# A change to a kernel

A Trainium2 kernel in raw Bass. Each change is traced through the code before it is run; then its result is given, and at the end why.

## The inputs

From the reference program:

~~~python
D_MODEL = 1024
BATCH = 1
SEQ = 512
DEPTH = 2
DEC_BATCH = 8
DEC_SEQ = 16
PAST_LEN = 1024
CHUNK = 64
N_EVEN = (DEPTH + 1) // 2
N_ODD = DEPTH // 2
H_A = 4
DK_A = 64
DV_A = 128
R_A = 16
GATE_NORM_A = 16.0
A_QK = H_A * DK_A
A_V = H_A * DV_A
H_B = 8
D_B = 64
B_W = H_B * D_B
BAND_CHUNKS = 8
WIN_B = BAND_CHUNKS * CHUNK
MAX_REL = 128
H_C = 16
D_C = 64
C_W = H_C * D_C
Q_BLOCK = 128
FOX_BIAS_INIT = 2.0
D_FF = 2816
EPS = 1e-6
E_IN = 2 * A_QK + 2 * A_V + R_A + 3 * B_W
O_IN = 3 * C_W + H_C
kernel_name = "hybrid_streaming_gla_band_fox_macaron"
_drawn_inputs = setup_inputs
def setup_inputs(seed: int = 0) -> dict:
    key = jax.random.key(seed)
    ks = iter(jax.random.split(key, 32))
    def nrm(shape, scale):
        return jax.random.normal(next(ks), shape, jnp.float32) * scale
    lb = min(WIN_B, PAST_LEN)
    return {
        "x_prompt": nrm((BATCH, SEQ, D_MODEL), 1.0),
        "x_sample": nrm((DEC_BATCH, DEC_SEQ, D_MODEL), 1.0),
        "state_gla": nrm((N_EVEN, DEC_BATCH, H_A, DK_A, DV_A), 0.5),
        "cache_band_k": nrm((N_EVEN, DEC_BATCH, lb, H_B, D_B), 1.0),
        "cache_band_v": nrm((N_EVEN, DEC_BATCH, lb, H_B, D_B), 1.0),
        "cache_fox_k": nrm((N_ODD, DEC_BATCH, PAST_LEN, H_C, D_C), 1.0),
        "cache_fox_v": nrm((N_ODD, DEC_BATCH, PAST_LEN, H_C, D_C), 1.0),
        "cache_fox_logf": jax.nn.log_sigmoid(FOX_BIAS_INIT + nrm((N_ODD, DEC_BATCH, PAST_LEN, H_C), 1.0)),
        "norm_g": 1.0 + nrm((DEPTH, 3, D_MODEL), 0.05),
        "ffn_w_gu": nrm((DEPTH, 2, D_MODEL, 2 * D_FF), D_MODEL ** -0.5),
        "ffn_w_down": nrm((DEPTH, 2, D_FF, D_MODEL), D_FF ** -0.5),
        "even_w_in": nrm((N_EVEN, D_MODEL, E_IN), D_MODEL ** -0.5),
        "gla_w_alpha_up": nrm((N_EVEN, R_A, A_QK), R_A ** -0.5),
        "gla_b_alpha": nrm((N_EVEN, A_QK), 0.1),
        "gla_norm_g": 1.0 + nrm((N_EVEN, DV_A), 0.05),
        "band_rel_bias": nrm((N_EVEN, H_B, 2 * MAX_REL + 1), 0.5),
        "even_w_out": nrm((N_EVEN, A_V + B_W, D_MODEL), (A_V + B_W) ** -0.5),
        "odd_w_in": nrm((N_ODD, D_MODEL, O_IN), D_MODEL ** -0.5),
        "fox_b_f": FOX_BIAS_INIT + nrm((N_ODD, H_C), 0.1),
        "odd_w_out": nrm((N_ODD, C_W, D_MODEL), C_W ** -0.5),
        "final_norm_g": 1.0 + nrm((D_MODEL,), 0.05),
    }
def setup_inputs(seed=0):
    import zlib
    import numpy as np
    out = dict(_drawn_inputs(seed))
    spreads = {}
    factors = {}
    for name, (base, spread) in spreads.items():
        noise = np.random.default_rng([zlib.crc32(name.encode()), seed]).standard_normal(out[name].shape)
        drawn = base * np.exp(spread * noise) if base else spread * noise
        out[name] = __import__('jax').numpy.asarray(drawn.astype(out[name].dtype))
    for name, factor in factors.items():
        out[name] = (out[name] * factor).astype(out[name].dtype)
    return out
~~~

## The kernel

This version passes the check below. Parts that the changes do not touch are left out, as marked.

~~~python
import numpy as np
import concourse.bass as bass
from concourse import mybir
from contextlib import ExitStack
F32 = mybir.dt.float32
F32R = mybir.dt.float32r
BF16 = mybir.dt.bfloat16
I32 = mybir.dt.int32
ALU = mybir.AluOpType
ACT = mybir.ActivationFunctionType
P = 128
D_MODEL, SEQ, DEC_BATCH, DEC_SEQ, PAST = 1024, 512, 8, 16, 1024
T = SEQ + DEC_BATCH * DEC_SEQ
TT = T // P
# ... lines 15 to 17 left out
FF_A = 12
FF_B = D_FF // P - FF_A
CHUNK, WIN = 64, 512
H_A, DK, DV = 4, 64, 128
# ... lines 22 to 49 left out
def trunk_program(nc, ins, outs):
# ... lines 51 to 62 left out
    def place(name, shape, dt, at):
        return nc.alloc_sbuf_tensor_at(name, shape, dt, offset=at)
# ... lines 65 to 84 left out
    ident = const("ident", [P, P])
    ones = const("ones", [P, P])
    mean_model = const("mean_model", [P, 1])
    mean_head = const("mean_head", [P, 1])
    gains = const("gains", [P, (NORMS + 1) * KT])
    keep16 = const("keep16", [P, P])
# ... lines 91 to 96 left out
    rs = [const(f"rs{i}", [P, 20]) for i in range(4)]
# ... lines 98 to 108 left out
    keep64 = const("keep64", [P, P])
    own_rows = const("own_rows", [P, DEC_BATCH])
    w_alpha = const("w_alpha", [R_A + 1, H_A * DK])
    head_gain = const("head_gain", [P, 1])
    chunk_last = const("chunk_last", [P, 2, 16])
    at_e = (c_at[0] + 63) // 64 * 64
    end = nc.sbuf_usable_end
    tile_b = T * 4
    inv_rms = place("inv_rms", [P, T], F32, at_e + 7 * tile_b)
    qa = place("qa", [P, 2, T], F32, at_h)
    ka = place("ka", [P, 2, T], F32, at_h + 2 * tile_b)
    ag = place("ag", [P, 4, T], F32, at_h + 4 * tile_b)
    va = place("va", [P, TT, 512], F32, at_h + 8 * tile_b)
    qb = place("qb", [P, 4, T], F32, at_h + 12 * tile_b)
    kb = place("kb", [P, 4, T], F32, at_h + 16 * tile_b)
    vb = place("vb", [P, TT, 512], F32, at_h + 20 * tile_b)
    ls_tmp = place("ls_tmp", [P, TT * 256], F32, at_g)
    decay = place("decay", [P, 2, T], F32, at_g)
    o_head = place("o_head", [P, H_A, T], F32, at_g)
# ... lines 128 to 137 stand in the diff
    att = place("att", [P, TT, 512], F32, at_xn)
    k_own = place("k_own", [P, DEC_BATCH, 256], F32, at_xn + 10240)
    s_hist = place("s_hist", [P, 9, 2, P], F32, at_xn + 18432)
    k_tok = place("k_tok", [P, TT, 256], F32, at_g + 2 * tile_b)
    s_dec = place("s_dec", [P, DEC_BATCH, 2, P], F32, at_xn + 32768)
    RING = 5
    kv_ring = [place(f"kv_ring{r}", [P, 4, 512], F32, at_w + r * SLAB * 4) for r in range(RING)]
    p_s = place("p_s", [P, 2, 2, SEQ], F32, at_w + RING * SLAB * 4)
    def attention_tiles(tag, at_prompt, at_sample, cols):
        t = {}
        t["p_bias"] = place(tag + "_p_bias", [P, 2, 2, SEQ], F32, at_prompt)
        t["p_pt"] = place(tag + "_p_pt", [P, 2, 2, SEQ], F32, at_prompt + 8192)
        t["s_pt"] = place(tag + "_s_pt", [P, cols], F32, at_prompt + 16384)
        assert at_prompt + 16384 + cols * 4 <= end
        t["s_s"] = [place(f"{tag}_s_s{u}", [P, cols], F32, at_sample + u * cols * 4) for u in range(2)]
# ... lines 153 to 156 left out
    band_tiles = attention_tiles("band", at_e, at_g, WIN + P)
    fox_tiles = attention_tiles("fox", at_dead, at_g, PAST + P)
    qc = place("qc", [P, KT, T], F32, at_hid[1])
    kc = place("kc", [P, KT, T], F32, at_hid[1] + KT * tile_b)
    vc = place("vc", [P, TT, D_MODEL], F32, at_hid[1] + 2 * KT * tile_b)
    clf = place("clf", [P, 8, P], F32, at_e)
    after_w = place("after_w", [P, 1024], F32, at_e + 4096)
    c_after = place("c_after", [P, 1024], F32, at_e + 8192)
    upto_w = place("upto_w", [P, SEQ], F32, at_e + 12288)
    lf_tok = place("lf_tok", [P, TT, H_C], F32, at_e + 14336)
    logit = place("logit", [H_C, T], F32, at_g)
    lf = place("lf", [H_C, T], F32, at_g + tile_b)
    lf_tmp = place("lf_tmp", [H_C, T], F32, at_g + 2 * tile_b)
    neg_f = place("neg_f", [H_C, T], F32, at_g + 3 * tile_b)
    ps = ctx.enter_context(nc.psum_tensor("ps", [P, 8, 512], F32))
    def unit_ap(u):
        return ps[:, 2 * u:2 * u + 2, 0:HALF]
    def flat(bank, n, cols):
        return ps[:, bank:bank + n, :].rearrange("p b c -> p (b c)")[:, 0:cols]
# ... lines 176 to 198 left out
    rs_step, diag_done = sem("rs_step"), sem("diag_done")
# ... lines 200 to 208 left out
    def load_slabs(sp, ph, kind, first, count, n0, fresh=0, given=0):
# ... lines 210 to 213 left out
        for s in range(given, fresh):
            src, width = slab_src(ph, kind, first + s)
            sp.dma_start(w_raw[:, (n0 + s) % 2, 0:width], src).then_inc(raw_loaded[(n0 + s) % 2], 16)
        with sp.Fori(fresh // 2, count // 2) as i:
            for u in range(2):
                one(first + 2 * i + u, n0 + 2 * i + u, (n0 + u) % 2)
# ... lines 220 to 224 left out
    def hi_next(i, step, u, n0, units_before, cols=SLAB):
# ... lines 226 to 229 left out
        nc.scalar.activation(w_hi[:, slot, 0:cols], w_raw[:, slot, 0:cols], ACT.Copy).then_inc(hi_done, 1)
    def lo_next(pool, n, slot, cols=SLAB):
        pool.wait_ge(hi_done, n + 1)
        nc.gpsimd.tensor_tensor(out=w_lo[:, slot, 0:cols], in0=w_raw[:, slot, 0:cols],
                                in1=w_hi[:, slot, 0:cols].bitcast(F32),
                                op=ALU.subtract).then_inc(lo_done, 1)
    def mm_tile(unit, slot, tile0, kts, a_hi, a_lo, before_k=None):
        last = None
        for k in range(kts):
# ... lines 239 to 242 left out
            for t, (w_part, a_part) in enumerate(terms):
                for half in range(2):
                    last = nc.tensor.matmul(ps[:, 2 * unit + half, 0:HALF], w_part[:, slot, w:w + P],
# ... lines 246 to 250 left out
    RS_OPS = 2 + 3 * 3
    def rs_chain(dve, src, c0, cols, done0):
        ms, y, a, b = (t[:, c0:c0 + cols] for t in rs)
        nc.vector.tensor_scalar(out=ms, in0=src, scalar1=EPS, scalar2=None, op0=ALU.add).then_inc(rs_step, 1)
        dve.wait_ge(rs_step, done0 + 1)
        nc.vector.tensor_scalar(out=y.bitcast(I32), in0=ms.bitcast(I32), scalar1=-0.5, scalar2=RSQRT_SEED,
                                op0=ALU.mult, op1=ALU.add).then_inc(rs_step, 1)
        n = done0 + 2
        for _ in range(3):
            dve.wait_ge(rs_step, n)
            nc.vector.tensor_tensor(out=a, in0=y, in1=y, op=ALU.mult).then_inc(rs_step, 1)
            dve.wait_ge(rs_step, n + 1)
            nc.vector.scalar_tensor_tensor(out=b, in0=a, scalar=-0.5, in1=ms, op0=ALU.mult,
                                           op1=ALU.mult).then_inc(rs_step, 1)
            dve.wait_ge(rs_step, n + 2)
            nc.vector.scalar_tensor_tensor(out=y, in0=b, scalar=1.5, in1=y, op0=ALU.add,
                                           op1=ALU.mult).then_inc(rs_step, 1)
            n += 3
    RS_NORM0 = {}
    at = 0
    for r in range(NORMS + 1):
        RS_NORM0[r] = at
# ... lines 273 to 279 stand in the diff
        DIAG0[r] = at
        at += TT
        if r < len(PLAN) and PLAN[r]["kind"] == "even":
            DIAG0["gla"] = at
            at += TT * H_A
    def norm_stats(pe, r, q0):
# ... lines 286 to 290 left out
        bank = 2 * ((q0 + 1) % 4)
        for tt in range(TT):
            last = nc.tensor.matmul(ps[:, bank, tt:tt + 1], sq_sum[:, tt * P:(tt + 1) * P], mean_model[:, :],
                                    start=True, stop=True)
        last.then_inc(stats_ready, 1)
    def norm_spread(pe, r, q0):
        pe.wait_ge(diag_done, DIAG0[r] + TT)
        bank = 2 * ((q0 + 1) % 4)
        for tt in range(TT):
            last = nc.tensor.matmul(flat(bank, 2, T)[:, tt * P:(tt + 1) * P], ones[:, :],
                                    gate[:, 0, tt * P:(tt + 1) * P], start=True, stop=True)
        last.then_inc(unit_ready, 1)
    def norm_dve(dve, r, q0):
        bank = 2 * ((q0 + 1) % 4)
        dve.wait_ge(stats_ready, r + 1)
        rs_chain(dve, ps[:, bank, 0:TT], 0, TT, RS_NORM0[r])
        dve.wait_ge(rs_step, RS_NORM0[r] + RS_OPS)
        for tt in range(TT):
            nc.vector.tensor_scalar(out=gate[:, 0, tt * P:(tt + 1) * P], in0=ident[:, :],
                                    scalar1=rs[1][:, tt:tt + 1], scalar2=None,
                                    op0=ALU.mult).then_inc(diag_done, 1)
# ... lines 312 to 314 left out
        nc.vector.tensor_copy(inv_rms[:, :], flat(bank, 2, T)).then_inc(unit_free, 1)
        dve.wait_ge(unit_free, q0 + 1)
    def final_norm(dve, q0):
        norm_dve(dve, NORMS, q0)
        dve.wait_ge(unit_ready, q0 + 1)
        for k in range(KT):
            nc.vector.scalar_tensor_tensor(out=y_out[:, k, :], in0=x_res[:, k, :],
                                           scalar=gains[:, NORMS * KT + k:NORMS * KT + k + 1],
                                           in1=flat(2 * ((q0 + 1) % 4), 2, T), op0=ALU.mult,
                                           op1=ALU.mult).then_inc(y_done, 1)
    def split_dve(dve, r, m, k0, side):
        hi, lo = xn[side]
        g_col = gains[:, r * KT + m:r * KT + m + 1] if isinstance(m, int) else gains[:, bass.ds(m + r * KT, 1)]
        nc.vector.tensor_scalar(out=row_of(hi, m), in0=row_of(x_res, m), scalar1=g_col, scalar2=None,
                                op0=ALU.mult).then_inc(xn_hi_done, 1)
        dve.wait_ge(xn_hi_done, m + (k0 + 1))
        nc.vector.scalar_tensor_tensor(out=row_of(lo, m), in0=row_of(x_res, m), scalar=g_col,
                                       in1=row_of(hi, m).bitcast(F32), op0=ALU.mult,
                                       op1=ALU.subtract).then_inc(xn_lo_done, 1)
    def add_dve(dve, m, q, u, coef):
        dve.wait_ge(unit_ready, q + 1)
        nc.vector.scalar_tensor_tensor(out=tile_of(x_res, m), in0=unit_ap(u), scalar=coef, in1=tile_of(x_res, m),
                                       op0=ALU.mult, op1=ALU.add).then_inc(unit_free, 1)
    def acc_dve(dve, m, u, sq_base):
# ... lines 339 to 341 left out
        nc.vector.tensor_tensor(out=sq_sum[:, :], in0=sq_sum[:, :], in1=gate[:, u % 2, :],
                                op=ALU.add).then_inc(acc_done, 1)
    def sq_act(act, m, u, sq_base):
# ... lines 345 to 350 left out
        nc.scalar.activation(gate[:, u % 2, :], row_of(x_res, m), ACT.Square).then_inc(sq_done, 1)
# ... lines 352 to 407 left out
    def ffn_act(act, ph):
# ... lines 409 to 412 left out
        for kind, count, per, n0, q0 in ffn_segments(ph):
            if kind.startswith("up"):
                hb = h0 + (0 if kind == "up_a" else FF_A)
                def body(i, u, before):
# ... lines 417 to 421 left out
                    nc.scalar.activation(row_of(h_hi, s), prod[:, u, :], ACT.Copy).then_inc(h_hi_done, 1)
# ... lines 423 to 469 left out
    def ffn_dve(dve, ph):
# ... lines 471 to 473 left out
        for kind, count, per, n0, q0 in ffn_segments(ph):
            if kind.startswith("up"):
                hb = h0 + (0 if kind == "up_a" else FF_A)
                def body(s, u, g_unit, u_unit):
# ... lines 478 to 480 left out
                    nc.vector.tensor_tensor(out=halves(gate[:, u, :]), in0=unit_ap(g_unit % 4),
                                            in1=halves(inv_rms[:, :]), op=ALU.mult).then_inc(unit_free, 1)
                    dve.wait_ge(unit_ready, s * 2 + (q0 + 2))
                    nc.vector.tensor_tensor(out=halves(prod[:, u, :]), in0=unit_ap(u_unit % 4),
                                            in1=halves(inv_rms[:, :]), op=ALU.mult).then_inc(unit_free, 1)
                    dve.wait_ge(silu_done, s + (hb + 1))
                    dve.wait_ge(unit_free, s * 2 + (q0 + 2))
                    nc.vector.tensor_tensor(out=prod[:, u, :], in0=prod[:, u, :], in1=gate[:, u, :],
                                            op=ALU.mult).then_inc(prod_done, 1)
# ... lines 490 to 620 left out
    def proj_dve(dve, ph, small, fm_tiles, tok_dst, own):
# ... lines 622 to 634 left out
        for s in range(TOK_SLABS):
            dst = tok_dst(s)
            for tt in range(TT):
                dve.wait_ge(unit_ready, q0 + 4 * s + (1, 2, 4)[tt // 2])
                ins_ = nc.vector.tensor_scalar(out=dst[:, tt, :], in0=ps[:, (2 * q0 + tt) % 8, 0:256],
                                               scalar1=rs[1][:, tt:tt + 1], scalar2=None, op0=ALU.mult)
                if tt in (1, 3, 4):
                    ins_.then_inc(unit_free, 2 if tt == 4 else 1)
# ... lines 643 to 666 left out
    class Attention:
# ... lines 668 to 745 left out
        def load_sample_bias(self, sp, n):
            if n >= 2:
                sp.wait_ge(self.spt_ready, len(self.parts) * (n - 1))
            for cols, src in self.loads["sample_bias"](n):
                sp.dma_start(self.tiles["s_s"][n % 2][:, cols], src).then_inc(self.sbias_loaded[n % 2], 16)
# ... lines 751 to 769 left out
        def pe(self, pe):
# ... lines 771 to 773 left out
            def logits(i, it):
                g, n, cols = 8 * i + 2 * it, P * (it + 1), slice(it * P, (it + 1) * P)
                if g:
                    pe.wait_ge(self.max_step, g)
                for hh in range(2):
                    rows = slice(64 * hh, 64 * hh + 64)
# ... lines 780 to 796 left out
            def values(i, it):
# ... lines 798 to 800 left out
                for jt in range(it + 1):
                    for hh in range(2):
                        rows = slice(64 * hh, 64 * hh + 64)
# ... lines 804 to 853 left out
            def s_turn_out(n):
                pe.wait_ge(self.so_scaled, n + 1)
                nc.tensor.transpose(ps[:, 7, P:2 * P], s_o[:, :], ident[:, :]).then_inc(self.sot_ready, 1)
            self.run("pe", dict(S=logits, T=turn_probs, V=values, sS=s_logits, sT=s_turn_probs, sV=s_values,
                                sX=s_turn_out))
        def act(self, act, first_slab):
# ... lines 860 to 867 left out
            def copy_probs(i, l):
# ... lines 869 to 872 left out
                nc.scalar.activation(p_pt[:, hh, it % 2, 0:n], ps[:, 2, 0:n], ACT.Copy).then_inc(self.pt_copied, 1)
            def out_hi(i):
                act.wait_ge(self.o_ready, 4 * i + 4)
                nc.scalar.activation(self.o_hi[:, i + self.out0, 0:SEQ], ps[:, 3, 0:SEQ],
                                     ACT.Copy).then_inc(self.ot_hi, 1)
# ... lines 878 to 882 left out
            def s_copy_probs(n, part):
# ... lines 884 to 887 left out
                nc.scalar.activation(s_pt[:, t0 * P:(t0 + count) * P], ps[:, 4 + t0 // 4, 0:count * P],
                                     ACT.Copy).then_inc(self.spt_copied, 1)
            def s_out_hi(n):
                b, g = self.stream(n)
                act.wait_ge(self.sot_ready, n + 1)
                for hh in range(2):
                    nc.scalar.activation(self.out_ap(self.o_hi, b, g, hh), self.turned(hh),
                                         ACT.Copy).then_inc(self.sot_hi, 1)
            self.run("act", dict(E=exps, C=copy_probs, H=out_hi, sE=s_exps, sC=s_copy_probs, sH=s_out_hi,
                                 W=lambda i: first_slab()))
        def out_ap(self, t, b, g, hh):
            return t[64 * hh:64 * hh + 64, self.out0 + 4 * g:self.out0 + 4 * g + 4,
                     SEQ + b * DEC_SEQ:SEQ + (b + 1) * DEC_SEQ]
        def turned(self, hh):
            return ps[64 * hh:64 * hh + 64, 7, P:2 * P].rearrange("p (j h i) -> p j h i", j=4, h=2)[:, :, hh, :]
        def pool(self, pool):
            qz_s = self.tiles["qz_s"]
            pool.wait_ge(masks_cast, 5)
            def s_queries(n):
# ... lines 907 to 909 left out
                frames = self.q[:, 4 * g:4 * g + 4, SEQ + b * DEC_SEQ:SEQ + (b + 1) * DEC_SEQ]
                nc.gpsimd.tensor_tensor(out=qz_s[:, n % 2, :, :].rearrange("p j (h i) -> p j h i", h=2),
                                        in0=frames.unsqueeze(2).broadcast_to([P, 4, 2, DEC_SEQ]),
                                        in1=own_head[:, :].unsqueeze(1).unsqueeze(3).broadcast_to([P, 4, 2, DEC_SEQ]),
                                        op=ALU.mult).then_inc(self.sqz_done, 1)
            def scale_probs(i, l):
# ... lines 916 to 918 left out
                nc.gpsimd.tensor_scalar(out=tile, in0=tile, scalar1=row_inv[:, l:l + 1], scalar2=None,
                                        op0=ALU.mult).then_inc(self.scaled, 1)
            self.run("pool", dict(N=scale_probs, sQ=s_queries))
        def dve(self, dve):
            p_bias, s_s, s_o = (self.tiles[t] for t in ("p_bias", "s_s", "s_o"))
            def maxes(i, l):
# ... lines 925 to 932 left out
                nc.vector.tensor_tensor_reduce(out=p_s[:, hh, it % 2, 0:n], in0=p_bias[:, i % 2, hh, b0:b0 + n],
                                               in1=ps[:, hh, 0:n], scale=-1.0, scalar=-LOWEST, op0=ALU.add,
# ... lines 935 to 938 left out
            def out_lo(i):
                dve.wait_ge(self.ot_hi, i + 1)
                nc.vector.tensor_tensor(out=self.o_lo[:, i + self.out0, 0:SEQ], in0=ps[:, 3, 0:SEQ],
                                        in1=self.o_hi[:, i + self.out0, 0:SEQ].bitcast(F32),
                                        op=ALU.subtract).then_inc(self.ot_lo, 1)
            def s_maxes(n):
                cols, u = self.cached + P, n % 2
# ... lines 946 to 948 left out
                nc.vector.tensor_tensor_reduce(out=s_s[u][:, 0:cols], in0=s_s[u][:, 0:cols], in1=flat(4, 3, cols),
                                               scale=-1.0, scalar=-LOWEST, op0=ALU.add, op1=ALU.min,
                                               accum_out=s_neg_max[:, u:u + 1]).then_inc(self.smax_step, 1)
            def s_scale_out(n):
# ... lines 953 to 957 left out
                nc.vector.tensor_scalar(out=s_o[:, :], in0=ps[:, 7, 0:P], scalar1=s_row_inv[:, u:u + 1],
                                        scalar2=None, op0=ALU.mult).then_inc(self.so_scaled, 1)
# ... lines 960 to 971 left out
    p_bias_dram = nc.dram_tensor("p_bias_dram", (H_C, PB_COPIES, SEQ), F32, kind="Internal").ap()
    s_bias_dram = nc.dram_tensor("s_bias_dram", (P, DEC_SEQ, PAST + P), F32, kind="Internal").ap()
# ... lines 974 to 978 left out
    fox = Attention(
        "fox", H_C // 2, PAST, qc, kc, vc, 0, xn[1], True, FOX_ORDER, fox_tiles,
        dict(keys=lambda n, ch: ins["fox_kc"][n % 2, n // 2, :, 4 * ch:4 * ch + 4, :],
             values=lambda n, ch: ins["fox_vc"][n % 2, n // 2, :, 4 * ch:4 * ch + 4, :],
                 prompt_bias=lambda i, hh: p_bias_dram[2 * i + hh].unsqueeze(1).broadcast_to([PB_COPIES, P // PB_COPIES, SEQ]),
             bias_cols=lambda it: 0,
             sample_bias=lambda n: [(slice(0, PAST + P),
                                     s_bias_dram[8 * n:8 * n + 8].rearrange("h i c -> (h i) c"))]))
    g = lambda name: sem("gla_" + name)
    g_ls, g_loga, g_exp, g_last, g_dec = (g(n) for n in ("ls", "loga", "exp", "last", "dec"))
    g_qk, g_kown, g_att, g_attm = (g(n) for n in ("qk", "kown", "att", "attm"))
    g_kv, g_s, g_sd, g_o, g_oc, g_sq, g_stat = (g(n) for n in ("kv", "s", "sd", "o", "oc", "sq", "stat"))
# ... lines 991 to 997 stand in the diff
        unit = lambda n: flat(2 * ((q + n) % 4), 2, 1024)
        if s == 2:
            for tt in range(TT):
                if tt in (0, 4):
                    pe.wait_ge(unit_free, q - 3 + tt // 4)
                last = nc.tensor.matmul(unit(tt // 4)[:, tt % 4 * 256:(tt % 4 + 1) * 256], ar[:, tt * P:(tt + 1) * P],
# ... lines 1004 to 1006 left out
        elif s == 4:
            pe.wait_ge(g_loga, 1)
            for ft in range(2):
                pe.wait_ge(unit_free, q - 3 + ft)
                for tt in range(TT):
                    last = nc.tensor.matmul(unit(ft)[:, tt * P:(tt + 1) * P],
                                            log_a[:, tt * 256 + ft * P:tt * 256 + (ft + 1) * P],
# ... lines 1014 to 1020 stand in the diff
                for ft in range(2):
                    c0 = tt % 4 * 256 + ft * P
                    last = nc.tensor.transpose(unit(tt // 4)[:, c0:c0 + P], ka[:, ft, tt * P:(tt + 1) * P],
# ... lines 1024 to 1107 stand in the diff
            nc.scalar.activation(ls_tmp[:, :], log_a[:, :], ACT.Abs).then_inc(g_ls, 1)
            act.wait_ge(g_ls, 1)
            nc.scalar.activation(ls_tmp[:, :], ls_tmp[:, :], ACT.Exp, scale=-1.0).then_inc(g_ls, 1)
            act.wait_ge(g_ls, 2)
            nc.scalar.activation(ls_tmp[:, :], ls_tmp[:, :], ACT.Ln, bias=1.0).then_inc(g_ls, 1)
        elif s == 4:
            act.wait_ge(unit_free, fm_unit(ph, 4) + 8)
            nc.scalar.activation(e_cum[:, :, :], decay[:, :, :], ACT.Exp).then_inc(g_exp, 1)
            nc.scalar.activation(k_in[:, :, :], decay[:, :, :], ACT.Exp, scale=-1.0).then_inc(g_exp, 1)
        elif s == 5:
            act.wait_ge(g_dec, 4)
            nc.scalar.activation(decay[:, :, :], decay[:, :, :], ACT.Exp, scale=-1.0).then_inc(g_exp, 1)
# ... lines 1120 to 1135 stand in the diff
    def gla_among_dve(dve, ph, j):
        def take_units(s, copies):
            q = fm_unit(ph, s) + 2 * s - 2
            for n, (dst, cols) in enumerate(copies):
                dve.wait_ge(unit_ready, q + n + 1)
                nc.vector.tensor_copy(dst, flat(2 * ((q + n) % 4), 2, cols)).then_inc(unit_free, 1)
        spans = ((0, SEQ, CHUNK, 0), (SEQ, T, DEC_SEQ, 8))
        if j == 4:
            take_units(2, ((log_a[:, 0:1024], 1024), (log_a[:, 1024:1280], 256)))
        elif j == 6:
# ... lines 1146 to 1148 left out
        elif j == 8:
# ... lines 1150 to 1156 left out
        elif j == 9:
            dve.wait_ge(g_last, 4)
            dve.wait_ge(g_exp, 2)
            for ft in range(2):
                for lo, hi, n, at_ in spans:
                    nc.vector.tensor_tensor(
                        out=decay[:, ft, lo:hi].rearrange("p (c i) -> p c i", i=n),
                        in0=decay[:, ft, lo:hi].rearrange("p (c i) -> p c i", i=n),
# ... lines 1165 to 1184 stand in the diff
            turned = k_tok[:, :, :].rearrange("p t c -> p (t c)")
# ... lines 1186 to 1226 stand in the diff
                dve.wait_ge(g_on, 2 * h)
# ... lines 1228 to 1258 stand in the diff
        pool.wait_ge(p_state_stored, 16)
        for h in range(H_A):
            pool.wait_ge(g_ohi, h + 1)
            nc.gpsimd.tensor_tensor(out=xn[0][1][:, h, :], in0=o_head[:, h, :], in1=xn[0][0][:, h, :].bitcast(F32),
                                    op=ALU.subtract).then_inc(g_olo, 1)
    f_ls, f_lf, f_loaded, f_scratch = (sem("fgate_" + n) for n in ("ls", "lf", "loaded", "scratch"))
    def fgate_pe(pe, ph, s):
        n = OWN_UNITS["odd"].get(s, 0)
        q = fm_unit(ph, s) + 2 * s - n
        bank = lambda k: 2 * ((q + k) % 4)
        if s == 4:
            pe.wait_ge(unit_free, q - 3)
            pe.wait_ge(f_lf, 1)
            for tt in range(TT):
                last = nc.tensor.transpose(ps[:, bank(0), tt * H_C:(tt + 1) * H_C], lf[:, tt * P:(tt + 1) * P],
                                           ident[0:H_C, 0:H_C])
            last.then_inc(unit_ready, 1)
        elif s == 6:
# ... lines 1277 to 1279 left out
            for tt in range(TT - 1):
                nc.tensor.matmul(ps[0:H_C, b, tt * P:SEQ], lf_tok[:, tt, :], upto_w[:, 0:SEQ - tt * P],
                                 start=tt == 0, stop=tt == TT - 2)
            nc.tensor.matmul(ps[0:H_C, b + 1, 0:P], lf_tok[:, TT - 1, :], keep16[:, :], start=True,
# ... lines 1284 to 1286 left out
            for t in range(7, -1, -1):
                for half in ((0, 1) if t >= 4 else (0,)):
                    j0 = 512 * half
                    n_keys = min(512, P * (t + 1) - j0)
                    c0 = 896 - P * t + j0
                    last = nc.tensor.matmul(ps[:, b + half, 0:n_keys], clf[:, t, :], after_w[:, c0:c0 + n_keys],
# ... lines 1293 to 1302 left out
    def fgate_dve(dve, ph, j):
# ... lines 1304 to 1307 left out
        elif j == 8:
            q = fm_unit(ph, 4) + 8 - 1
            dve.wait_ge(unit_ready, q + 1)
            nc.vector.tensor_copy(lf_tok[:, :, :].rearrange("p t h -> p (t h)"),
                                  ps[:, 2 * (q % 4), 0:TT * H_C]).then_inc(unit_free, 1)
        elif j == 12:
            q = fm_unit(ph, 6) + 12 - 2
            dve.wait_ge(unit_ready, q + 1)
            nc.vector.tensor_scalar(out=neg_f[:, :], in0=flat(2 * (q % 4), 2, T)[0:H_C], scalar1=-1.0, scalar2=None,
                                    op0=ALU.mult).then_inc(unit_free, 1)
            dve.wait_ge(unit_ready, q + 2)
            nc.vector.tensor_copy(c_after[:, :], flat(2 * ((q + 1) % 4), 2, PAST)).then_inc(unit_free, 1)
    EVEN = next(ph for ph in PLAN if ph["kind"] == "even")
    ODD = next(ph for ph in PLAN if ph["kind"] == "odd")
    consts = [(ident, "ident"), (ones, "ones"), (mean_model, "mean_model"), (mean_head, "mean_head"),
              (cum64, "cum64"), (cum16, "cum16"), (keep64, "keep64"), (keep16, "keep16"),
# ... lines 1324 to 1327 left out
    def _(sp):
# ... lines 1329 to 1337 left out
        for ph in PLAN:
            if ph["kind"] == "ffn":
                for kind, count, per, n0, q0 in ffn_segments(ph):
                    first = FF_A if kind == "up_b" else 0
                    load_slabs(sp, ph, kind, first, count, n0, fresh=2 if n0 == 0 else 0, given=1 if n0 == 0 else 0)
# ... lines 1343 to 1346 left out
            if ph["kind"] == "odd":
# ... lines 1348 to 1353 left out
                sp.dma_start(p_bias_dram, neg_f[:, 0:SEQ].unsqueeze(1).broadcast_to([H_C, PB_COPIES, SEQ])
                             ).then_inc(f_scratch, 16)
                for b in range(DEC_BATCH):
                    sp.dma_start(s_bias_dram[b * H_C:(b + 1) * H_C, :, PAST:],
                                 neg_f[:, SEQ:].unsqueeze(1).broadcast_to([H_C, DEC_SEQ, P])).then_inc(f_scratch, 16)
                half = DEC_SEQ // 2
                repeated = c_after[:, :].unsqueeze(1).broadcast_to([P, half, PAST])
# ... lines 1361 to 1366 left out
                sp.wait_ge(f_scratch, 16 * (3 + DEC_BATCH))
# ... lines 1368 to 1374 left out
            if ph["kind"] == "even":
                sp.wait_ge(unit_free, m["out"][1])
                sp.dma_start(s_dec[:, :, :, :], ins["state"]).then_inc(s_dec_loaded, 16)
                for n in (0, 1):
                    band.load_keys(sp, n)
                band.load_values(sp, 0, 0)
                band.load_keys(sp, 2)
# ... lines 1382 to 1390 stand in the diff
                band.first_slabs_space(sp)
            else:
                sp.wait_ge(unit_free, m["out"][1])
                fox.load_keys(sp, 0)
                sp.dma_start(outs["fox_v"][:, :, early:], vc[:, :, early:]).then_inc(kv_odd_stored, 16)
                fox.load_keys(sp, 1)
# ... lines 1397 to 1409 left out
    def _(pool):
# ... lines 1411 to 1418 left out
        for ph in PLAN:
            if ph["kind"] == "ffn":
                ffn_pool(pool, ph)
            else:
                proj_pool(pool, ph)
                if ph["kind"] == "even":
                    gla_pool(pool, ph)
                    pool.wait_ge(g_olo, H_A)
                    pool.wait_ge(s_state_stored, 16)
                    band.pool(pool)
                else:
                    pool.wait_ge(unit_free, mix_at(ph)["out"][1])
                    pool.wait_ge(f_scratch, 16 * (3 + DEC_BATCH))
# ... lines 1432 to 1435 left out
    def _(act):
        act.wait_ge(half_loaded, 16)
        nc.scalar.activation(w_hi[:, 0, 0:SLAB // 2], w_raw[:, 0, 0:SLAB // 2], ACT.Copy).then_inc(half_hi, 1)
        act.wait_ge(raw_loaded[0], 16)
        nc.scalar.activation(w_hi[:, 0, SLAB // 2:], w_raw[:, 0, SLAB // 2:], ACT.Copy).then_inc(hi_done, 1)
        for k in range(KT):
            act.wait_ge(x_loaded[k // 2], 16)
            nc.scalar.activation(first_squares[:, k, :], x_res[:, k, :], ACT.Square).then_inc(sq_done, 1)
        for ph in PLAN:
            if ph["kind"] == "ffn":
                ffn_act(act, ph)
            elif ph["kind"] == "even":
# ... lines 1448 to 1452 left out
            else:
                proj_act(act, ph, lambda s: fgate_act(act, ph, s))
                act.wait_ge(unit_free, mix_at(ph)["out"][1])
                act.wait_ge(f_scratch, 16 * (3 + DEC_BATCH))
# ... lines 1457 to 1461 left out
    def _(dve):
# ... lines 1463 to 1467 left out
        for k in range(KT):
            dve.wait_ge(sq_done, k + 1)
            dve.wait_ge(acc_done, k + 1)
            nc.vector.tensor_tensor(out=sq_sum[:, :], in0=sq_sum[:, :], in1=first_squares[:, k, :],
                                    op=ALU.add).then_inc(acc_done, 1)
        dve.wait_ge(consts_loaded, 16 * len(consts))
        nc.vector.tensor_copy(ident_b[:, :], ident[:, :]).then_inc(masks_cast, 1)
# ... lines 1475 to 1480 left out
        for ph in PLAN:
            if ph["kind"] == "ffn":
                ffn_dve(dve, ph)
            elif ph["kind"] == "even":
                nc.vector.memset(ar[:, :], 1.0).then_inc(g_ar, 1)
                def take_ar(unit):
                    dve.wait_ge(g_ar, 1)
                    nc.vector.tensor_tensor(out=halves(ar[0:R_A, :]), in0=unit_ap(unit)[0:R_A],
                                            in1=halves(inv_rms[0:R_A, :]), op=ALU.mult).then_inc(unit_free, 1)
# ... lines 1490 to 1496 left out
                dve.wait_ge(g_olo, H_A)
# ... lines 1498 to 1501 left out
            else:
                def take_logits(unit):
                    nc.vector.tensor_tensor(out=halves(logit[:, :]), in0=unit_ap(unit)[0:H_C],
                                            in1=halves(inv_rms[0:H_C, :]), op=ALU.mult).then_inc(unit_free, 1)
                    dve.wait_ge(unit_free, ph["unit"] + 2)
                    nc.vector.tensor_scalar(out=logit[:, :], in0=logit[:, :], scalar1=bias_f[:, 0:1], scalar2=None,
                                            op0=ALU.add).then_inc(logit_done, 1)
# ... lines 1509 to 1511 left out
                dve.wait_ge(f_scratch, 16 * (3 + DEC_BATCH))
# ... lines 1513 to 1518 left out
    def _(pe):
        for ph in PLAN:
            if ph["kind"] == "ffn":
                ffn_pe(pe, ph)
            elif ph["kind"] == "even":
# ... lines 1524 to 1526 left out
                pe.wait_ge(g_olo, H_A)
# ... lines 1528 to 1634 left out
~~~

## The check

Each version is built for the chip and then run in the instruction-level simulator with its race detector on. The run must end, and the outputs must be finite and agree with the reference within bounds. A version can fail by a data race, a semaphore race, a deadlock, NaN or inf, wrong values, a read of memory that it has not written, or a refusal by the build. The simulator fills memory that was never written with NaN and refuses most reads of bytes that still belong to an earlier tile.

## Change 1, to the kernel above

~~~diff
--- before.py
+++ after.py
@@ -128,10 +128,9 @@
     ar = place("ar", [R_A + 1, T], F32, at_e)
     log_a = place("log_a", [P, TT * 256], F32, at_e + tile_b)
     e_cum = place("e_cum", [P, 2, T], F32, at_e + 3 * tile_b)
-    qa1 = place("qa1", [P, 2, T], F32, at_e + tile_b)
     k_in = place("k_in", [P, 2, T], F32, at_e + 5 * tile_b)
     assert at_e + 7 * tile_b <= end
-    sq_head = place("sq_head", [P, T], F32, at_e)
+    sq_head = [place(f"sq_head{u}", [P, T], F32, at_e + u * tile_b) for u in range(2)]
     diag_a = place("diag_a", [P, 2, TT, P], F32, at_e + 5 * tile_b)
     o_tmp = place("o_tmp", [P, T], F32, at_e + 7 * tile_b)
     assert at_e + 8 * tile_b <= end
@@ -273,7 +272,7 @@
         at += RS_OPS
         if r < len(PLAN) and PLAN[r]["kind"] == "even":
             RS_NORM0["gla"] = at
-            at += RS_OPS * H_A
+            at += RS_OPS * 2
     DIAG0 = {}
     at = 0
     for r in range(NORMS + 1):
@@ -991,7 +990,6 @@
     g_r, g_on, g_sg, g_ohi, g_olo, g_ar = (g(n) for n in ("r", "on", "sg", "ohi", "olo", "ar"))
     s_dec_loaded, p_state_stored, s_state_stored = sem("s_dec_loaded"), sem("p_state_stored"), sem("s_state_stored")
     kv_even_stored, kv_odd_stored, logf_stored = sem("kv_even_stored"), sem("kv_odd_stored"), sem("logf_stored")
-    q_head = (qa, qa1)
     head_rows = [slice(64 * (h % 2), 64 * (h % 2) + 64) for h in range(H_A)]
     def gla_among_pe(pe, ph, s):
         q = fm_unit(ph, s) + 2 * s - 2
@@ -1014,7 +1012,7 @@
                                             (cum16 if tt == TT - 1 else cum64)[:, :], start=True, stop=True)
                 last.then_inc(unit_ready, 1)
         elif s == IN_SLABS:
-            pe.wait_ge(g_qk, 6)
+            pe.wait_ge(g_qk, 3)
             for tt in range(TT):
                 if tt in (0, 4):
                     pe.wait_ge(unit_free, q - 3 + tt // 4)
@@ -1024,84 +1022,93 @@
                                                ident[:, :])
                 if tt in (3, 4):
                     last.then_inc(unit_ready, 1)
+    def head_psum(h):
+        return flat((2, 4, 0, 6)[h], 2, T)
+    def pair_stats(pair):
+        return ps[:, (5, 7)[pair], 256:256 + 2 * TT]
+    def chunk_kv(c):
+        return ps[:, c, 0:256].rearrange("p (a v) -> p a v", a=2)
+    def pair_att(tt):
+        c0 = tt % 2 * 256
+        return ps[:, 2:8, c0:c0 + 256].rearrange("p (b r) (a c) -> p b r a c", r=2, a=2)[:, tt // 2, :, :, :]
+    def stream_kv(b):
+        return ps[:, 2 + b // 2, b % 2 * 256:b % 2 * 256 + 256].rearrange("p (a v) -> p a v", a=2)
     def gla_pe(pe, ph):
         m = mix_at(ph)
         pe.wait_ge(unit_free, m["out"][1])
         for tt in range(TT):
             for h in range(H_A):
                 cols = slice(tt * P, (tt + 1) * P)
-                last = nc.tensor.matmul(ps[:, 3 + tt, h * P:(h + 1) * P], k_in[:, h // 2, cols],
-                                        q_head[h % 2][:, h // 2, cols], start=True, stop=True)
+                last = nc.tensor.matmul(pair_att(tt)[:, h % 2, h // 2, :], k_in[head_rows[h], h // 2, cols],
+                                        qa[head_rows[h], h // 2, cols], start=True, stop=True)
             last.then_inc(g_att, 1)
         for c in range(SEQ // CHUNK):
             rows = slice(64 * (c % 2), 64 * (c % 2) + 64)
             if c >= 2:
-                pe.wait_ge(g_s, 4 * (c - 1))
-            for pair in range(2):
-                last = nc.tensor.matmul(ps[:, c % 2, pair * 256:(pair + 1) * 256],
-                                        k_tok[rows, c // 2, pair * P:(pair + 1) * P],
-                                        va[rows, c // 2, pair * 256:(pair + 1) * 256], start=True, stop=True)
+                pe.wait_ge(g_attm, min(c // 2 * 2, TT))
+            for h in range(H_A):
+                last = nc.tensor.matmul(chunk_kv(c)[head_rows[h], h // 2, :],
+                                        k_tok[rows, c // 2, h * DK:(h + 1) * DK],
+                                        va[rows, c // 2, h * P:(h + 1) * P], start=True, stop=True)
             last.then_inc(g_kv, 1)
         pe.wait_ge(g_attm, TT)
-        pe.wait_ge(g_s, 4 * (SEQ // CHUNK))
+        pe.wait_ge(g_s, 2 * (SEQ // CHUNK))
         pe.wait_ge(s_dec_loaded, 16)
-        def head_out(h):
-            q, pair = q_head[h % 2], h // 2
-            o = flat(2 + 2 * (h % 2), 2, T)
-            if h >= 2:
-                pe.wait_ge(g_oc, h - 1)
+        def pair_out(pair):
+            heads = (2 * pair, 2 * pair + 1)
             for tt in range(TT):
-                nc.tensor.matmul(o[:, tt * P:(tt + 1) * P], va[:, tt, h * P:(h + 1) * P],
-                                 att[:, tt, h * P:(h + 1) * P], start=True, stop=False)
+                for h in heads:
+                    nc.tensor.matmul(head_psum(h)[:, tt * P:(tt + 1) * P], va[:, tt, h * P:(h + 1) * P],
+                                     att[:, tt, h * P:(h + 1) * P], start=True, stop=False)
                 if tt < TT - 1:
                     for c in (2 * tt, 2 * tt + 1):
                         if c:
                             cols = slice(c * CHUNK, (c + 1) * CHUNK)
-                            last = nc.tensor.matmul(o[:, cols], s_hist[:, c, pair, :], q[:, pair, cols],
-                                                    start=False, stop=c % 2 == 1)
+                            for h in heads:
+                                nc.tensor.matmul(head_psum(h)[:, cols], s_hist[head_rows[h], c, pair, :],
+                                                 qa[head_rows[h], pair, cols], start=False, stop=c % 2 == 1)
                 else:
                     for b in range(DEC_BATCH):
                         cols = slice(SEQ + b * DEC_SEQ, SEQ + (b + 1) * DEC_SEQ)
-                        last = nc.tensor.matmul(o[:, cols], s_dec[:, b, pair, :], q[:, pair, cols],
-                                                start=False, stop=b == DEC_BATCH - 1)
+                        for h in heads:
+                            last = nc.tensor.matmul(head_psum(h)[:, cols], s_dec[head_rows[h], b, pair, :],
+                                                    qa[head_rows[h], pair, cols], start=False,
+                                                    stop=b == DEC_BATCH - 1)
             last.then_inc(g_o, 1)
-        def head_stat(h):
-            pe.wait_ge(g_sq, h + 1)
-            for tt in range(TT):
-                last = nc.tensor.matmul(ps[:, 6, h * TT + tt:h * TT + tt + 1], sq_head[:, tt * P:(tt + 1) * P],
-                                        mean_head[:, :], start=True, stop=True)
-            last.then_inc(g_stat, 1)
+        def pair_stat(pair):
+            pe.wait_ge(g_oc, 2 * pair + 2)
+            for h in (2 * pair, 2 * pair + 1):
+                pe.wait_ge(g_sq, h + 1)
+                for tt in range(TT):
+                    last = nc.tensor.matmul(pair_stats(pair)[:, h % 2 * TT + tt:h % 2 * TT + tt + 1],
+                                            sq_head[h % 2][:, tt * P:(tt + 1) * P], mean_head[:, :], start=True,
+                                            stop=True)
+                last.then_inc(g_stat, 1)
         def head_spread(h):
             pe.wait_ge(diag_done, DIAG0["gla"] + TT * (h + 1))
-            if h:
-                pe.wait_ge(g_on, 2 * h - 1)
             for tt in range(TT):
-                last = nc.tensor.matmul(flat(0, 2, T)[:, tt * P:(tt + 1) * P], ones[:, :], diag_a[:, h % 2, tt, :],
+                last = nc.tensor.matmul(head_psum(h)[:, tt * P:(tt + 1) * P], ones[:, :], diag_a[:, h % 2, tt, :],
                                         start=True, stop=True)
             last.then_inc(g_r, 1)
-        head_out(0)
-        head_out(1)
-        head_stat(0)
-        head_out(2)
+        def streams_kv(first):
+            pe.wait_ge(g_kown, 1)
+            for b in range(first, first + 4):
+                for h in range(H_A):
+                    last = nc.tensor.matmul(stream_kv(b)[head_rows[h], h // 2, :], k_own[:, b, h * DK:(h + 1) * DK],
+                                            va[:, TT - 1, h * P:(h + 1) * P], start=True, stop=True)
+                last.then_inc(g_kv, 1)
+        pair_out(0)
+        pair_out(1)
+        pair_stat(0)
         head_spread(0)
-        head_stat(1)
-        head_out(3)
         head_spread(1)
-        head_stat(2)
-        pe.wait_ge(g_kown, 1)
-        pe.wait_ge(g_oc, 3)
-        for b in range(DEC_BATCH):
-            if b >= 2:
-                pe.wait_ge(g_sd, 4 * (b - 1))
-            for pair in range(2):
-                last = nc.tensor.matmul(ps[:, 2 + b % 2, pair * 256:(pair + 1) * 256],
-                                        k_own[:, b, pair * P:(pair + 1) * P],
-                                        va[:, TT - 1, pair * 256:(pair + 1) * 256], start=True, stop=True)
-            last.then_inc(g_kv, 1)
-            if b == 3:
-                head_stat(3)
-                head_spread(2)
+        pair_stat(1)
+        pe.wait_ge(g_on, 2)
+        streams_kv(0)
+        head_spread(2)
         head_spread(3)
+        pe.wait_ge(g_on, 4)
+        streams_kv(4)
     def gla_among_act(act, ph, s):
         if s == 2:
             act.wait_ge(unit_free, fm_unit(ph, 2) + 4)
@@ -1120,16 +1127,18 @@
         elif s == 6:
             nc.scalar.activation(ag[:, :, :], ag[:, :, :], ACT.Silu).then_inc(g_sg, 1)
     def gla_act(act, ph):
-        for h in range(H_A):
-            act.wait_ge(g_o, h + 1)
-            if h == 2:
+        for pair in range(2):
+            heads = (2 * pair, 2 * pair + 1)
+            act.wait_ge(g_o, pair + 1)
+            if pair:
                 act.wait_ge(g_kown, 1)
-            nc.scalar.activation(o_head[:, h, :], flat(2 + 2 * (h % 2), 2, T), ACT.Copy).then_inc(g_oc, 1)
-            act.wait_ge(g_oc, h + 1)
-            if h:
-                act.wait_ge(g_stat, h)
-            nc.scalar.activation(sq_head[:, :], o_head[:, h, :], ACT.Square).then_inc(g_sq, 1)
-        act.wait_ge(g_o, H_A)
+            for h in heads:
+                nc.scalar.activation(o_head[:, h, :], head_psum(h), ACT.Copy).then_inc(g_oc, 1)
+            for h in heads:
+                act.wait_ge(g_oc, h + 1)
+                if pair:
+                    act.wait_ge(g_stat, h - 1)
+                nc.scalar.activation(sq_head[h % 2][:, :], o_head[:, h, :], ACT.Square).then_inc(g_sq, 1)
         for h in range(H_A):
             act.wait_ge(g_on, 2 * h + 2)
             nc.scalar.activation(xn[0][0][:, h, :], o_head[:, h, :], ACT.Copy).then_inc(g_ohi, 1)
@@ -1165,20 +1174,14 @@
                         in1=chunk_last[:, ft, at_:at_ + 8].unsqueeze(2).broadcast_to([P, 8, n]),
                         op=ALU.subtract).then_inc(g_dec, 1)
         elif j == 10:
-            nc.vector.tensor_tensor(out=qa1[64:P, :, :], in0=qa[64:P, :, :], in1=e_cum[64:P, :, :],
+            nc.vector.tensor_tensor(out=qa[:, :, :], in0=qa[:, :, :], in1=e_cum[:, :, :],
                                     op=ALU.mult).then_inc(g_qk, 1)
-            nc.vector.tensor_tensor(out=qa[0:64, :, :], in0=qa[0:64, :, :], in1=e_cum[0:64, :, :],
-                                    op=ALU.mult).then_inc(g_qk, 1)
-        elif j == 11:
-            nc.vector.memset(qa1[0:64, :, :], 0.0).then_inc(g_qk, 1)
-            dve.wait_ge(g_qk, 1)
-            nc.vector.memset(qa[64:P, :, :], 0.0).then_inc(g_qk, 1)
         elif j == 12:
             nc.vector.tensor_tensor(out=k_in[:, :, :], in0=k_in[:, :, :], in1=ka[:, :, :],
                                     op=ALU.mult).then_inc(g_qk, 1)
         elif j == 13:
             dve.wait_ge(g_exp, 3)
-            dve.wait_ge(g_qk, 5)
+            dve.wait_ge(g_qk, 2)
             nc.vector.tensor_tensor(out=ka[:, :, :], in0=ka[:, :, :], in1=decay[:, :, :],
                                     op=ALU.mult).then_inc(g_qk, 1)
         elif j == 2 * IN_SLABS:
@@ -1186,41 +1189,39 @@
             take_units(IN_SLABS, ((turned[:, 0:1024], 1024), (turned[:, 1024:1280], 256)))
     def gla_dve(dve, ph):
         for tt in range(TT):
-            dve.wait_ge(g_att, tt + 1)
-            keep = (keep16 if tt == TT - 1 else keep64)[:, :].unsqueeze(1).broadcast_to([P, H_A, P])
-            nc.vector.tensor_tensor(out=att[:, tt, :].rearrange("p (h c) -> p h c", h=H_A),
-                                    in0=ps[:, 3 + tt, :].rearrange("p (h c) -> p h c", h=H_A), in1=keep,
-                                    op=ALU.mult).then_inc(g_attm, 1)
+            dve.wait_ge(g_att, min(tt // 2 * 2 + 2, TT))
+            keep = (keep16 if tt == TT - 1 else keep64)[:, :].unsqueeze(1).unsqueeze(1).broadcast_to([P, 2, 2, P])
+            nc.vector.tensor_tensor(out=att[:, tt, :].rearrange("p (a r c) -> p r a c", a=2, r=2), in0=pair_att(tt),
+                                    in1=keep, op=ALU.mult).then_inc(g_attm, 1)
         for c in range(SEQ // CHUNK):
             dve.wait_ge(g_kv, c + 1)
             if c:
-                dve.wait_ge(g_s, 4 * c)
-            for h in range(H_A):
-                rows, pair = head_rows[h], h // 2
-                kv = ps[rows, c % 2, pair * 256 + (h % 2) * P:pair * 256 + (h % 2 + 1) * P]
+                dve.wait_ge(g_s, 2 * c)
+            for pair in range(2):
+                kv = chunk_kv(c)[:, pair, :]
                 if c == 0:
-                    ins_ = nc.vector.tensor_copy(s_hist[rows, 1, pair, :], kv)
+                    ins_ = nc.vector.tensor_copy(s_hist[:, 1, pair, :], kv)
                 else:
                     col = (c + 1) * CHUNK - 1
-                    ins_ = nc.vector.scalar_tensor_tensor(out=s_hist[rows, c + 1, pair, :],
-                                                          in0=s_hist[rows, c, pair, :],
-                                                          scalar=e_cum[rows, pair, col:col + 1], in1=kv,
+                    ins_ = nc.vector.scalar_tensor_tensor(out=s_hist[:, c + 1, pair, :], in0=s_hist[:, c, pair, :],
+                                                          scalar=e_cum[:, pair, col:col + 1], in1=kv,
                                                           op0=ALU.mult, op1=ALU.add)
                 ins_.then_inc(g_s, 1)
         dve.wait_ge(unit_free, mix_at(ph)["out"][1])
         nc.vector.tensor_tensor(out=k_own[:, :, :], in0=k_tok[:, TT - 1, :].unsqueeze(1).broadcast_to([P, DEC_BATCH, 256]),
                                 in1=own_rows[:, :].unsqueeze(2).broadcast_to([P, DEC_BATCH, 256]),
                                 op=ALU.mult).then_inc(g_kown, 1)
-        def head_norm(h):
-            dve.wait_ge(g_stat, h + 1)
-            rs_chain(dve, ps[:, 6, h * TT:(h + 1) * TT], h * TT, TT, RS_NORM0["gla"] + h * RS_OPS)
-            dve.wait_ge(rs_step, RS_NORM0["gla"] + (h + 1) * RS_OPS)
-            if h >= 2:
-                dve.wait_ge(g_r, h - 1)
-            for tt in range(TT):
-                nc.vector.tensor_scalar(out=diag_a[:, h % 2, tt, :], in0=ident[:, :],
-                                        scalar1=rs[1][:, h * TT + tt:h * TT + tt + 1], scalar2=None,
-                                        op0=ALU.mult).then_inc(diag_done, 1)
+        def pair_norm(pair):
+            dve.wait_ge(g_stat, 2 * pair + 2)
+            rs_chain(dve, pair_stats(pair), pair * 2 * TT, 2 * TT, RS_NORM0["gla"] + pair * RS_OPS)
+            dve.wait_ge(rs_step, RS_NORM0["gla"] + (pair + 1) * RS_OPS)
+            if pair:
+                dve.wait_ge(g_r, 2)
+            for h in (2 * pair, 2 * pair + 1):
+                for tt in range(TT):
+                    nc.vector.tensor_scalar(out=diag_a[:, h % 2, tt, :], in0=ident[:, :],
+                                            scalar1=rs[1][:, h * TT + tt:h * TT + tt + 1], scalar2=None,
+                                            op0=ALU.mult).then_inc(diag_done, 1)
         def head_gated(h):
             dve.wait_ge(g_r, h + 1)
             if h:
@@ -1228,31 +1229,25 @@
             else:
                 dve.wait_ge(g_sg, 1)
             nc.vector.scalar_tensor_tensor(out=o_tmp[:, :], in0=o_head[:, h, :], scalar=head_gain[:, 0:1],
-                                           in1=flat(0, 2, T), op0=ALU.mult, op1=ALU.mult).then_inc(g_on, 1)
+                                           in1=head_psum(h), op0=ALU.mult, op1=ALU.mult).then_inc(g_on, 1)
             dve.wait_ge(g_on, 2 * h + 1)
             nc.vector.tensor_tensor(out=o_head[:, h, :], in0=o_tmp[:, :], in1=ag[:, h, :],
                                     op=ALU.mult).then_inc(g_on, 1)
         def stream_states(b):
-            dve.wait_ge(g_kv, SEQ // CHUNK + b + 1)
-            for h in range(H_A):
-                rows, pair = head_rows[h], h // 2
-                col = SEQ + (b + 1) * DEC_SEQ - 1
+            dve.wait_ge(g_kv, SEQ // CHUNK + b // 2 * 2 + 2)
+            col = SEQ + (b + 1) * DEC_SEQ - 1
+            for pair in range(2):
                 nc.vector.scalar_tensor_tensor(
-                    out=s_dec[rows, b, pair, :], in0=s_dec[rows, b, pair, :], scalar=e_cum[rows, pair, col:col + 1],
-                    in1=ps[rows, 2 + b % 2, pair * 256 + (h % 2) * P:pair * 256 + (h % 2 + 1) * P],
-                    op0=ALU.mult, op1=ALU.add).then_inc(g_sd, 1)
-        head_norm(0)
-        head_norm(1)
+                    out=s_dec[:, b, pair, :], in0=s_dec[:, b, pair, :], scalar=e_cum[:, pair, col:col + 1],
+                    in1=stream_kv(b)[:, pair, :], op0=ALU.mult, op1=ALU.add).then_inc(g_sd, 1)
+        pair_norm(0)
         head_gated(0)
-        head_norm(2)
         head_gated(1)
-        for b in range(3):
+        pair_norm(1)
+        for b in range(4):
             stream_states(b)
         head_gated(2)
-        for b in range(3, 6):
-            stream_states(b)
-        head_norm(3)
-        for b in range(6, DEC_BATCH):
+        for b in range(4, DEC_BATCH):
             stream_states(b)
         head_gated(3)
     def gla_pool(pool, ph):
@@ -1382,9 +1377,9 @@
                 band.load_values(sp, 1, 0)
                 sp.dma_start(outs["band_k"], kb[:, :, :]).then_inc(kv_even_stored, 16)
                 sp.dma_start(outs["band_v"], vb[:, :, :]).then_inc(kv_even_stored, 16)
-                sp.wait_ge(g_s, 4 * (SEQ // CHUNK))
+                sp.wait_ge(g_s, 2 * (SEQ // CHUNK))
                 sp.dma_start(outs["p_state"], s_hist[:, SEQ // CHUNK, :, :]).then_inc(p_state_stored, 16)
-                sp.wait_ge(g_sd, 4 * DEC_BATCH)
+                sp.wait_ge(g_sd, 2 * DEC_BATCH)
                 sp.dma_start(outs["s_state"], s_dec[:, :, :, :]).then_inc(s_state_stored, 16)
                 sp.wait_ge(g_olo, H_A)
                 band.sp(sp, keys_given=3, values_given=2)
~~~

### Trace

1. Hunks.
- `qa1` is removed. `sq_head` becomes two tiles, at `at_e` and `at_e + tile_b`.
- `RS_NORM0["gla"]` reserves 2 chains.
- `q_head` is removed, and the transposes wait `g_qk` 3.
- New PSUM maps: `head_psum` (banks 2-3, 4-5, 0-1, 6-7), `pair_stats` (banks 5 and 7, columns 256:266), `chunk_kv` (bank c), `pair_att` (banks 2-7), `stream_kv` (banks 2-5).
- `gla_pe` uses 64-row operands and a new order. Touched, among others: `g_attm`, `g_s`, `g_o`, `g_oc`, `g_stat`, `g_on`, `g_kown`.
- `gla_act` works per pair.
- `gla_among_dve` has 3 `g_qk` increments.
- `gla_dve` uses pair-wide state updates, `pair_norm` and a new order.
- SP waits `g_s` 16 and `g_sd` 16.

2. Counts. `g_qk` rises at j=10, 12 and 13, so 3 in all; j=13 waits 2 and PE waits 3. `g_s` gets 2×8=16, `g_sd` 2×8=16, `g_kv` 8+8, `g_o` 2, `g_stat` 4. The rs chains total 2×11, matching the reservation. `diag_done` gets 20. All waited values are reachable. The removed memsets wrote only `qa1` and `qa[64:P]`, which now holds real queries.

3. `pair_att(tt)` covers banks 2+2(tt//2)+r: tt 0,1 use 2,3; tt 2,3 use 4,5; tt 4 uses 6,7. Even heads take operand rows 0:64 and write bank r=0. Odd heads take rows 64:128 and write r=1. The Trainium skill, "PSUM — Partial Sum Buffer", says different row tiles must not write one bank at the same time; here they get different banks. Within a bank all writers share one row tile. DVE waits `g_att` 2,2,4,4,5, so both tts sharing a bank pair are finished before the read. The views agree: `att` as (a r c) gives h=2a+r.

4. Chunk loop. Does PE write bank c while `att` is still read there? The wait `min(c // 2 * 2, TT)` gives 2 for c=2,3 (banks 2,3, read by tt 0,1), 4 for c=4,5, and 5 for c=6,7. Each read precedes the write. Banks 0,1 are covered by `unit_free`. Row tiles alternate with c%2, and neighbours use different banks. Bank 2 held att writes from row tile 0 and bank 3 from row tile 64; the `g_attm` wait implies these completed. Each chunk has its own bank, read after `g_kv` c+1. Outputs start at partition 0 or 64 with M=64, a legal column tile.

5. `pair_out`. `g_s` 16 closes all chunk reads before banks 0-7 are rewritten. Within one head's bank a K=128 matmul (`va`, `att`, start=True) is followed by K=64 matmuls on rows `head_rows[h]`, then the next tt's K=128 matmul. Is that two row tiles on one bank? The full-array matmul occupies the rows that the 64-row one needs, so they are not disjoint tiles that run side by side. The two disjoint tiles, even and odd head, write different banks (2 and 4; 0 and 6). How the simulator classes the full-against-half pair is not printed, so this remains an open risk. Written-bits: start=True at tt clears the bank's bits, but the previous tt's group has ended, and the accumulating columns lie inside the current tt's 128 columns. At tt=4 the second bank is used, columns 0:128.

6. `pair_stat(0)` writes bank 5, columns 256:266. Head 1's copy reads banks 4-5; `pe.wait_ge(g_oc, 2)` orders it. ACT's pair-1 copies read banks 0,1,6,7 meanwhile, which are other banks. DVE reads bank 5 after `g_stat` 2. `head_spread(1)` writes bank 5 after `diag_done` +10, which follows the chain. `pair_stat(1)` writes bank 7 after `g_oc` 4, DVE reads it after `g_stat` 4, and `head_spread(3)` waits `diag_done` +20. `head_spread(2)` writes banks 0,1 after `g_oc` 4 has been waited in `pair_stat(1)`. The removed `g_on` wait in `head_spread` guarded one shared bank pair, which no longer exists.

7. `sq_head[0]` lies over `ar`, and `sq_head[1]` over the first half of `log_a`. PE last read `log_a` at s==4, and DVE at j=6 or earlier, both before `g_o`. `e_cum` starts at 3·tile_b and is untouched. The rewrite for h=2 waits `g_stat` 1, and for h=3 `g_stat` 2; both cover the earlier reads.

8. `o_head[:, h]` sits at `at_g` + h·2560, and `k_tok` covers 5120 to 10240. Heads 2,3 overlay `k_tok`; `act.wait_ge(g_kown, 1)` and `g_o` close DVE's and PE's reads. Heads 0,1 overlay `decay`, last read at j=13, before `g_qk` 3.

9. `streams_kv(0)`: b=0,1 write bank 2, and b=2,3 write bank 3, columns 0:256 or 256:512. These are head 0's banks, read by `head_gated(0)`, whose first increment lies within `g_on` 2. `streams_kv(4)` writes banks 4,5 after `g_on` 4, which covers head 1's read. Bank 5's statistics were read earlier still. DVE waits `g_kv` 10,10,12,12,14,14,16,16, so each bank is complete before its read. `s_dec` is overwritten after `g_kv` 10, which fires after the `pair_out` matmuls; the Trainium skill, "TensorE: Matmul & The Clock Gate", states that matmuls end in program order.

10. Cross-engine PSUM overlap. DVE reads bank 2 in `stream_states(0)` while PE writes bank 3 or banks 0,1. `head_gated(1)` reads banks 4,5 while `pair_stat(1)` writes bank 7 and the streams write 2,3. `head_gated(2)` reads 0,1 while PE writes 6,7,4,5. The chain's read of bank 7 can overlap only writes to 2,3. No pair shares a bank.

11. `rs` reuse. `pair_norm(1)` uses columns 10:20, disjoint from 0:10 and inside width 20. `h * TT + tt` matches `pair * 2 * TT + h % 2 * TT + tt`. `diag_a` is rewritten after `g_r` 2. Its first write overlays `k_in`, read by the att matmuls before `g_stat` 2.

12. Deadlock. PE: `pair_stat(1)` needs `g_sq` 4, which ACT gives after `g_stat` 2, already raised. `g_on` 2 and 4 come from DVE before `pair_norm(1)`. `head_spread(2)` needs `pair_norm(1)`, which needs `g_stat` 4 and `g_r` 2, both issued earlier. `head_gated(2)` needs `g_r` 3, which PE raises without further DVE work. Every wait is met.

13. `o_tmp`: `head_gated(h)` waits `g_on` 2h before rewriting. ACT reads `o_head` after 2h+2, and the Square of head h finished before `g_r` h+1. Handover to band attention is via `g_olo`. `g_olo` 4 follows `head_gated(3)`, the last DVE step, issued after the stream-state reads; Pool also waits `s_state_stored`. The band waits on the remaining engines are partly left out.

14. Weighing. Counts, banks, overlays and indices close, and no certain fault appears. The riskiest new accesses are the stream writes into head banks, closed by `pe.wait_ge(g_on, 2)` and `pe.wait_ge(g_on, 4)`, and the mixed full and half row matmuls of step 5, where only a stricter bank rule could object. The forecast is a pass, with a PSUM bank conflict as the leading alternative.

Verdict before the run: it passes the check (chance of passing: 70 in 100).

### Result

The version passed the check. It also gave the right result on a Trainium2 chip.

## Why change 1 passed

A near version failed with a data race:

~~~text
PsumBankConflict: PSUM bank conflict (core 0): DVE READ(ps) and the earlier PE WRITE(ps) both use PSUM bank 2, partitions 0-31, and nothing orders them: the earlier instruction is PE instruction #4516 and engine DVE is only synchronized with PE instructions through #4513.
Prior Instruction I-9317 :  PE Matmult out=[dt.float32@ps_set+1408:[[4096, 128], [1, 128]]] in=[dt.float32@qa_99_set+768:[[1280, 64], [1, 128]], dt.float32@k_in_112_set+768:[[1280, 64], [1, 128]]] start_tensor_calc=True stop_tensor_calc=True tile_size=(64, 128) tile_position=(0, 0) 
[cut]
~~~

From that version to this one:

~~~diff
--- before.py
+++ after.py
@@ -1028,9 +1028,8 @@
         return ps[:, (5, 7)[pair], 256:256 + 2 * TT]
     def chunk_kv(c):
-        c0 = c // 2 % 2 * 256
-        return ps[:, c % 2, c0:c0 + 256].rearrange("p (a v) -> p a v", a=2)
+        return ps[:, c, 0:256].rearrange("p (a v) -> p a v", a=2)
     def pair_att(tt):
         c0 = tt % 2 * 256
-        return ps[:, 2:8, c0:c0 + 256].rearrange("p (r b) (a c) -> p r b a c", r=2, a=2)[:, :, tt // 2, :, :]
+        return ps[:, 2:8, c0:c0 + 256].rearrange("p (b r) (a c) -> p b r a c", r=2, a=2)[:, tt // 2, :, :, :]
     def stream_kv(b):
         return ps[:, 2 + b // 2, b % 2 * 256:b % 2 * 256 + 256].rearrange("p (a v) -> p a v", a=2)
@@ -1046,6 +1045,6 @@
         for c in range(SEQ // CHUNK):
             rows = slice(64 * (c % 2), 64 * (c % 2) + 64)
-            if c >= 4:
-                pe.wait_ge(g_s, 2 * (c - 3))
+            if c >= 2:
+                pe.wait_ge(g_attm, min(c // 2 * 2, TT))
             for h in range(H_A):
                 last = nc.tensor.matmul(chunk_kv(c)[head_rows[h], h // 2, :],
@@ -1191,5 +1190,5 @@
     def gla_dve(dve, ph):
         for tt in range(TT):
-            dve.wait_ge(g_att, tt + 1)
+            dve.wait_ge(g_att, min(tt // 2 * 2 + 2, TT))
             keep = (keep16 if tt == TT - 1 else keep64)[:, :].unsqueeze(1).unsqueeze(1).broadcast_to([P, 2, 2, P])
             nc.vector.tensor_tensor(out=att[:, tt, :].rearrange("p (a r c) -> p r a c", a=2, r=2), in0=pair_att(tt),
@@ -1236,5 +1235,5 @@
                                     op=ALU.mult).then_inc(g_on, 1)
         def stream_states(b):
-            dve.wait_ge(g_kv, SEQ // CHUNK + b + 1)
+            dve.wait_ge(g_kv, SEQ // CHUNK + b // 2 * 2 + 2)
             col = SEQ + (b + 1) * DEC_SEQ - 1
             for pair in range(2):
~~~

The tightest place is the bank that two `tt` values share. `pair_att` has `c0 = tt % 2 * 256`, so the even heads of tt=0 and tt=1 fill different columns of bank 2. The rule comes from the Trainium skill, "PSUM — Partial Sum Buffer": two engines must not touch one bank and quadrant at once, even at disjoint columns. The line that keeps this right is `dve.wait_ge(g_att, min(tt // 2 * 2 + 2, TT))`. It waits for 2, 2, 4, 4, 5, so VectorE reads a bank only after both writers have finished.

The near version waited `tt + 1`. In its message the offset 1408 is 2·512 + 384: bank 2, `c0` 256 plus 128 for `h // 2` = 1. The operand offset 768 is 640 + 128: pair 1, tt=1, at tile position (0, 0), so head 2. VectorE was synchronized through #4513, three instructions before #4516, which fits the last matmul of tt=0 raising `g_att` to 1. The read is not printed; in that version the one VectorE read between the waits for `g_att` 1 and 2 is the masking of tt=0, which reads bank 2.

The old kernel also had `tt + 1`, protected by `ps[:, 3 + tt, :]`, one bank per `tt`.

The trace in hindsight. Step 3 decided it: banks 2+2(tt//2)+r and the waits 2, 2, 4, 4, 5. Step 10 lists too few concurrent writes for `stream_states(0)`: PE may also write banks 6, 7, 4 and 5, none of them bank 2. Step 14 ranked the stream writes and the matmuls of step 5 as riskiest, while the near run broke at the `g_att` wait. The doubt of step 5, full-array against 64-row matmuls in one bank, is settled for the simulator; the chip run was right, but a right result does not establish a general rule for such a pair. Step 4 (the `unit_free` target), step 7 ("j=6 or earlier") and step 13 (band waits) rested on left-out lines.

To carry over. When a change packs the outputs of two loop trips into different columns of one PSUM bank, check that the other engine's read waits for the last matmul into that bank, not only for the trip it reads, or that the later matmuls into that bank wait for that read.
